# A change to a kernel

A Trainium2 kernel in raw Bass. Each change is traced through the code before it is run; then its result is given, and at the end why.

## The inputs

From the reference program:

~~~python
D_MODEL = 2048
BATCH = 1
SEQ = 256
DEPTH = 1
MIX_WIDTH = D_MODEL
DIFF_WIDTH = MIX_WIDTH // 2
MLA_WIDTH = MIX_WIDTH - DIFF_WIDTH
DH_DIFF = 64
DV_DIFF = 2 * DH_DIFF
H_DIFF = DIFF_WIDTH // DV_DIFF
QK_NOPE = 128
QK_ROPE = 64
QK_HEAD = QK_NOPE + QK_ROPE
V_MLA = 128
H_MLA = MLA_WIDTH // V_MLA
Q_LORA = 512
KV_LORA = 256
ROPE_THETA = 10000.0
D_FF = ((8 * D_MODEL + 3 * 256 - 1) // (3 * 256)) * 256
REL_BUCKETS = 32
REL_MAX_DIST = 128
Q_BLOCK = 128
EPS = 1e-6
Q_DIFF_COLS = H_DIFF * 2 * DH_DIFF
K_DIFF_COLS = H_DIFF * 2 * DH_DIFF
V_DIFF_COLS = H_DIFF * DV_DIFF
IN_COLS = Q_DIFF_COLS + K_DIFF_COLS + V_DIFF_COLS + Q_LORA + KV_LORA + QK_ROPE
N_MEM = 256
BRANCH_W = 1024
N_BRANCH = 3
CHUNK = 128
SG_GROUPS = 8
SG_GROUP_W = BRANCH_W // SG_GROUPS
SSM_GROUP_W = 16
SSM_GROUPS = BRANCH_W // SSM_GROUP_W
SSM_STATE = 64
XA_HEADS = 4
XA_HEAD_DIM = BRANCH_W // XA_HEADS
N_IN = 7 * BRANCH_W + N_BRANCH * D_MODEL
DT_MIN = 1e-3
DT_MAX = 1e-1
EIG_CLIP = 1e-4
def setup_inputs(seed=0):
    out = dict(first_inputs(seed))
    for name, value in second_inputs(seed + 1).items():
        if name != "x":
            out[name + "_2"] = value
    return out
def setup_inputs(seed=0):
    import zlib
    import numpy as np
    out = dict(_drawn_inputs(seed))
    spreads = {}
    factors = {'g_norm1': 8.0,
     'g_q_diff': 8.0,
     'g_k_diff': 8.0,
     'lambda_vecs': 8.0,
     'g_subln': 23.774,
     'g_q_a': 8.0,
     'g_kv_a': 8.0,
     'g_q_mla': 8.0,
     'g_k_mla': 8.0,
     'g_norm2': 7.068,
     'mem_norm_g_2': 41.711,
     'sg_ln_g_2': 42.456,
     'sg_ln_b_2': 64.0,
     'ssm_a_re_2': 64.0,
     'ssm_a_im_2': 26.352,
     'ssm_log_dt_2': 27.616,
     'ssm_b_re_2': 35.032,
     'ssm_b_im_2': 37.008,
     'ssm_c_re_2': 36.416,
     'ssm_c_im_2': 37.72,
     'glu_w_2': 27.0,
     'glu_b_2': 64.0,
     'pre_norm_g_2': 4.963,
     'post_norm_g_2': 8.0,
     'sg_w_2': 2.723,
     'sg_b_2': 8.0,
     'ssm_d_2': 8.0}
    for name, (base, spread) in spreads.items():
        noise = np.random.default_rng([zlib.crc32(name.encode()), seed]).standard_normal(out[name].shape)
        drawn = base * np.exp(spread * noise) if base else spread * noise
        out[name] = __import__('jax').numpy.asarray(drawn.astype(out[name].dtype))
    for name, factor in factors.items():
        out[name] = (out[name] * factor).astype(out[name].dtype)
    return out
~~~

## The kernel

This version passes the check below. Parts that the changes do not touch are left out, as marked.

~~~python
from contextlib import ExitStack, contextmanager
import numpy as np
import concourse.bass as bass
from concourse import mybir
F32 = mybir.dt.float32
F32R = mybir.dt.float32r
ALU = mybir.AluOpType
ACT = mybir.ActivationFunctionType
AXX = mybir.AxisListType.X
P = 128
SEQ = 256
TT = SEQ // P
D = 2048
KD = D // P
W = 512
# ... lines 16 to 19 left out
BW = 1024
IN2 = 7 * BW + 3 * D
SLOTS = 4
RING = 4
AW = 2 * W
LAMBDA_INIT = 0.2
# ... lines 26 to 40 left out
SMALL_DMAS = 8
S0 = "gggg"
# ... lines 43 to 46 left out
IN_ORDER = (6, 7, 0, 1, 2, 3, 4, 5)
G8 = "gggggggg"
B2 = "bbg" * 8
B7 = "gbgbgbgbgbgbgbg"
N0 = "gbgbgbgbgbgbgg"
D_EVEN = "gbgbgbgbgbgbgbgb"
D_FIRST = "ggggggggbbbbbbbb"
D_LATE = "ggggbbgbbgbbgbbg"
RING_AGAIN = (8, 9)
BY_RING = 7
QUARTERS = 4
TAU = 64
# ... lines 59 to 65 stand in the diff
          "a0", "a1", "a2", "a3", "read2", "x0", "x1", "x2", "x3", "read3", "y00", "y01", "y10", "y11", "b0", "b1", "b2", "b3",
          "m0", "m1", "m2", "m3", "m4", "m5", "m6", "m7"])
TILE = {name: k for k, name in enumerate(TILES)}
# ... lines 69 to 71 left out
class Place:
    SERIES = ("raw", "ring", "fold", "unit", "block", "chunk", "ada", "head", "norm", "tanh", "high", "link")
    def __init__(self, engine, name, link):
        self.engine, self.name, self.sem = engine, name, link
        self.n = dict.fromkeys(self.SERIES, 0)
        self.i, self.per = None, {}
    def at(self, series, ahead=0):
        v = self.n[series] + ahead
        return v if self.i is None or not self.per.get(series) else self.i * self.per[series] + v
    def step(self, series, k=1):
        self.n[series] += k
    def slot(self, series, slots):
        assert self.i is None or self.per.get(series, 0) % slots == 0
        return self.n[series] % slots
    def behind(self, start, u):
        return start + u - self.n["unit"]
    def landed(self):
        v = 16 * (self.n["raw"] // SLOTS + 1)
        return v if self.i is None else self.i * (16 * self.per["raw"] // SLOTS) + v
    def link(self, ins):
        ins.then_inc(self.sem, 1)
        self.step("link")
        self.engine.wait_ge(self.sem, self.at("link"))
    @contextmanager
    def loop(self, key, count, **per):
        if self.sem is not None:
            per["link"] = LINKS.get((self.name, key), 0)
        before = dict(self.n)
# ... lines 100 to 108 left out
def build(nc, t, out):
    ctx = ExitStack()
    with ctx:
        def sb(name, shape, dt=F32, stack=ctx):
            return stack.enter_context(nc.sbuf_tensor(name, shape, dt))
        def sem(name):
            return ctx.enter_context(nc.semaphore(name))
        sb("front", [P, 96])
        raw = sb("raw", [P, SLOTS, 2, W])
        w_hi = sb("w_hi", [P, SLOTS, 2, W], F32R)
        w_lo = sb("w_lo", [P, SLOTS, 2, W], F32R)
        x_hi = sb("x_hi", [P, KD, SEQ], F32R)
        x_lo = sb("x_lo", [P, KD, SEQ], F32R)
        kv_mem = sb("kv_mem", [P, 4096])
        mem_kT = kv_mem[:, 0:2048].rearrange("p (k t) -> p k t", t=SEQ)
        mem_v = kv_mem[:, 2048:4096].rearrange("p (a n) -> p a n", a=TT)
# ... lines 125 to 127 left out
        ident = sb("ident", [P, P])
# ... lines 129 to 133 left out
        mod_cols = sb("mod_cols", [P, 4, KD])
        comb = sb("comb", [P, 3, KD])
# ... lines 136 to 138 left out
        stats = sb("stats", [P, 12, TT])
        head_stats = sb("head_stats", [P, 64])
        lam = sb("lam", [P, 8])
# ... lines 142 to 152 left out
        def col(name, k=0, n=1):
            at = ROWS[name][0] + k
            return cols[:, at:at + n]
        with ExitStack() as ph:
# ... lines 157 to 164 stand in the diff
            lv_rows = sb("lv_rows", [P, 4, 64], stack=ph)
            rb_rows = sb("rb_rows", [32, HD], stack=ph)
            rb_wide = sb("rb_wide", [32, P], stack=ph)
            onehot = sb("onehot", [32, W], stack=ph)
            rb_line = sb("rb_line", [P, W], stack=ph)
# ... lines 170 to 234 left out
        wide_c = [prep[:, (4 + k) * BW:(5 + k) * BW] for k in range(2)]
        sgw = prep[:, BW:2 * BW].rearrange("p (g n) -> p g n", n=P)
# ... lines 237 to 239 left out
        psum = ctx.enter_context(nc.psum_tensor("psum", [P, 8, W], F32))
        line_dram = nc.dram_tensor("rel_line", (HD, P, W), F32, kind="Internal").ap()
        x1_dram = nc.dram_tensor("x1_kept", (P, TT * D), F32, kind="Internal").ap()
# ... lines 243 to 248 stand in the diff
        tile_free = [sem("tile0_free"), sem("tile1_free")]
        chunks_turned, chunks_high, chunks_taken = sem("chunks_turned"), sem("chunks_high"), sem("chunks_taken")
        ada_summed, ada_taken = sem("ada_summed"), sem("ada_taken")
        norm_asked, norm_given = sem("norm_asked"), sem("norm_given")
# ... lines 253 to 255 left out
        rows_in, mem_in, x_in, small_in, gate_b_in = (sem(n) for n in ("rows_in", "mem_in", "x_in", "small_in", "gate_b_in"))
        consts_set, c_tanh = sem("consts_set"), sem("c_tanh")
        mem_scaled, x_scaled, comb_set = sem("mem_scaled"), sem("x_scaled"), sem("comb_set")
        line_summed, line_set, line_out, bias_in = (sem(n) for n in ("line_summed", "line_set", "line_out", "bias_in"))
        heads_spread = sem("heads_spread")
        lam_dots, lam_exp = sem("lam_dots"), sem("lam_exp")
# ... lines 262 to 276 left out
        y_summed, y_squared, y_poly, y_tanh, y_set = (sem("y_" + n) for n in ("summed", "squared", "poly", "tanh", "set"))
# ... lines 278 to 282 left out
        def tok_view(x):
            return x.rearrange("(a p) n -> p a n", p=P)
        def pair(p):
            return psum[:, 2 * p:2 * p + 2, :]
        block = ctx.enter_context(nc.Block())
        @block.sync
        def _(sp):
            pl = Place(sp, "sp", None)
            views = {n: rows_view(t[n]) for n in (
                "w_ada", "w_in", "w_q_b", "w_kv_b", "w_out", "w_gate", "w_up", "w_down", "xa_wk", "xa_wv",
                "w_in_2", "glu_w", "w_branch", "w_out_2")}
            def walk(name, k, c, width=W):
# ... lines 295 to 300 stand in the diff
                    if kind == "b":
                        s = pl.slot("ring", RING)
                        sp.wait_ge(ring_used, pl.at("ring", 1))
                        sp.dma_start(ring[:, s, :], views["w_ada"][:, k, c:c + AW]).then_inc(ring_landed[s], 16)
                        pl.step("ring")
# ... lines 306 to 312 stand in the diff
                        pl.step("fold")
                    else:
                        name, k, c, width = next(src)
                        sp.dma_start(raw[:, s, :, 0:width], views[name][:, k:k + 2, bass.ds(c, width)]).then_inc(landed[s], 16)
                    pl.step("raw")
            def first_weights():
                for name, c in (("xa_wk", 0), ("xa_wv", 0), ("xa_wk", W), ("xa_wv", W)):
                    for k in range(0, KD, 2):
                        yield name, k, c, W
                for b in IN_ORDER:
# ... lines 323 to 333 stand in the diff
            load(A4)
            for b in range(3):
                load(C_Q[b], walk("w_q_b", 0, b * W, W))
            for b in range(4):
                load("g", walk("w_kv_b", 0, b * W, W))
            load(A8)
            for b in range(4):
                if b == 0:
                    load(D_FIRST[:8], walk("w_out", 0, 0, W))
                    sp.wait_ge(head_done, 2 + 16)
# ... lines 344 to 375 left out
            with pl.loop("w_out_2", 2, raw=16) as i:
                load(S0 + S0, walk("w_out_2", 0, i * 2 * W, W))
                load(S0 + S0, walk("w_out_2", 0, i * 2 * W + W, W))
            for a in range(TT):
                for h in range(2):
                    sp.wait_ge(out_set, 2 * a + h + 1)
                    sp.dma_start(tok_view(out)[:, a, h * BW:(h + 1) * BW], out_t[:, a, h * BW:(h + 1) * BW]).then_inc(stored, 16)
            sp.wait_ge(stored, 16 * 2 * TT)
        @block.tensor
# ... lines 385 to 391 stand in the diff
            pe.sem_inc(chunks_taken, 2)
            pe.sem_inc(ada_taken, 1)
            pe.sem_inc(head_done, 2)
            pe.sem_inc(tanh_used, 1)
            def turn(srcs, rows=P):
                bank = 4 + pl.slot("chunk", 2)
                pe.wait_ge(chunks_taken, pl.at("chunk", 1))
                for j, src in enumerate(srcs):
                    r = src.shape[0]
                    last = pe.transpose(psum[0:src.shape[1], bank, j * P:j * P + r], src, ident[0:r, 0:r])
                last.then_inc(chunks_turned, 1)
                pl.step("chunk")
            def turn_all(x, tiles):
                for k in range(0, tiles, 2):
                    turn([x[:, a, (k + j) * P:(k + j + 1) * P] for j in range(2) for a in range(TT)])
            def operand_ready():
                pe.wait_ge(chunks_taken, pl.at("chunk", 2))
            def banks_free():
                operand_ready()
                pe.wait_ge(pair_taken[0], (pl.n["block"] + 1) // 2 + 1)
                pe.wait_ge(pair_taken[1], pl.n["block"] // 2 + 1)
            state = {}
            def begin(hi, lo, tile, units, width=W):
                state.update(hi=hi, lo=lo, tile=tile, u=0, units=units, width=width)
            def multiply(seg):
                for kind in seg:
                    if kind != "g":
                        pl.step("fold")
                        pl.step("ring" if kind == "b" else "raw")
                        continue
                    pl.step("raw")
                    b, u, units, width = pl.slot("block", 2), state["u"], state["units"], state["width"]
                    if u == 0:
                        pe.wait_ge(pair_taken[b], pl.at("block", 0) // 2 + 1 if pl.i is None else taken_value(b))
                    pe.wait_ge(raw_used, pl.at("raw", SLOTS))
                    s = pl.slot("unit", SLOTS)
                    for a in range(TT):
                        for kk in range(2):
                            k = state["tile"] + 2 * u + kk
                            cut = slice(a * P, (a + 1) * P)
                            for n, (x, w) in enumerate(((state["hi"], w_hi), (state["lo"], w_hi), (state["hi"], w_lo))):
                                last = pe.matmul(pair(b)[:, a, 0:width], x[:, k, cut], w[:, s, kk, 0:width],
                                                 start=(u == 0 and kk == 0 and n == 0),
                                                 stop=(u == units - 1 and kk == 1 and n == 2))
                    last.then_inc(units_multiplied, 1)
                    pl.step("unit")
                    state["u"] += 1
                    if state["u"] == units:
                        pl.step("block")
            def taken_value(b):
                return pl.i * (pl.per["block"] // 2) + (pl.n["block"] // 2 + 1)
            def sum_ada():
                g = pl.n["ada"]
                if g < BY_RING:
                    pe.wait_ge(ring_used, RING + KD * (g + 1))
                elif g in RING_AGAIN:
                    pe.wait_ge(ring_used, RING + KD * (g + 1 - RING_AGAIN[0] + BY_RING))
                else:
                    pe.wait_ge(raw_used, pl.at("raw", SLOTS))
                pe.wait_ge(ada_taken, pl.at("ada", 1))
                at = sums_of(g)
                if g // 2 in (2, 5):
                    for j in range(2):
                        last = pe.matmul(psum[:, 6 + j, :], ones[:, :], at[:, j * W:(j + 1) * W], start=True, stop=True)
                else:
                    for j in range(8):
# ... lines 458 to 480 stand in the diff
                for u in range(8):
# ... lines 482 to 510 stand in the diff
                pe.wait_ge(chunks_taken, pl.at("chunk", 1))
                for j, k in enumerate((18, 8, 13, 20, 21)):
                    last = pe.transpose(psum[:, bank, j * 32:(j + 1) * 32], sm[:, k, :], ident[0:32, 0:32])
                last.then_inc(chunks_turned, 1)
                pl.step("chunk")
# ... lines 516 to 519 left out
            for n in range(1, 8):
                begin(x_hi, x_lo, 0, 8, in_width(IN_ORDER[n]))
                seg = B7 if n < 7 else G8
# ... lines 523 to 538 left out
            def turn_first():
                pe.wait_ge(ada_taken, pl.at("ada", 1))
                pe.wait_ge(chunks_taken, pl.at("chunk", 2))
# ... lines 542 to 546 left out
            def score_first():
                for s, bank in enumerate((0, 5)):
                    pe.wait_ge(head_taken, s + 1)
                    if s == 0:
                        pe.wait_ge(pair_taken[0], (pl.n["block"] + 1) // 2 + 1)
# ... lines 552 to 611 left out
            pe.wait_ge(pair_taken[0], (pl.n["block"] + 1) // 2 + 1)
            pe.wait_ge(chunks_taken, pl.at("chunk", 2))
            pe.wait_ge(head_max, 2)
            turn_diff(2)
            pe.wait_ge(pair_taken[1], pl.n["block"] // 2 + 1)
# ... lines 617 to 829 left out
            pe.wait_ge(chunks_taken, pl.at("chunk", 1))
# ... lines 831 to 847 left out
            pe.wait_ge(tile_free[0], TILE["B2"] // 2 + 1)
# ... lines 849 to 961 left out
        def _(act):
            pl = Place(act, "act", act_link)
            act.dma_start(ident[:, :], t["ident"]).then_inc(c_in, 16)
            for name, source in WIDE_ROWS.items():
# ... lines 966 to 973 stand in the diff
                        s, r = pl.slot("unit", SLOTS), pl.slot("raw", SLOTS)
                        act.wait_ge(landed[r], pl.landed())
                        act.wait_ge(units_multiplied, pl.at("unit", 1))
                        act.activation(w_hi[:, s, :, 0:width], raw[:, r, :, 0:width], ACT.Copy).then_inc(hi_ready, 1)
                        pl.step("unit")
                    pl.step("raw")
            def high(hi, scales=None, shifts=None, bank=None):
                c = pl.slot("chunk", 2)
                act.wait_ge(chunks_turned, pl.at("chunk", 1))
                if bank is None:
                    bank = 4 + c
                else:
                    act.wait_ge(chunks_taken, pl.at("chunk", 1))
                if scales is None:
                    src = psum[:, bank, :]
                else:
# ... lines 990 to 993 left out
                    src = turned[:, c, :]
                act.activation(hi, src.rearrange("p (k t) -> p k t", t=SEQ), ACT.Copy).then_inc(chunks_high, 1)
                pl.step("chunk")
            def high_all(hi, tiles, scale=None, shift=None):
                for k in range(0, tiles, 2):
                    high(hi[:, k:k + 2, :], scale and [scale(k), scale(k + 1)], shift and [shift(k), shift(k + 1)])
            def high_and_split(hi, kinds, scale=None, shift=None):
                for k in range(0, KD, 2):
                    high(hi[:, k:k + 2, :], scale and [scale(k), scale(k + 1)], shift and [shift(k), shift(k + 1)], 4 + k // 2 % 4)
                    split(kinds)
            def skip_chunks(n):
                pl.step("chunk", n)
            def all_multiplied():
                act.wait_ge(units_multiplied, pl.at("unit", SLOTS))
            def copy_out(dst, beyond, width=W):
                p = pl.slot("block", 2)
# ... lines 1010 to 1015 stand in the diff
            def tanh_out(dst, beyond):
                p = pl.slot("block", 2)
                act.wait_ge(units_multiplied, pl.at("unit", SLOTS - beyond))
                act.wait_ge(tanh_used, pl.at("tanh", 1))
                act.activation(dst, pair(p), ACT.Tanh, scale=0.5).then_inc(tanh_ready, 1)
                pl.step("tanh")
            def mean_square(x, junk, slot):
                for a in range(TT):
                    last = act.activation(junk[a], x[:, a, :], ACT.Square, accum_out=stats[:, slot, a:a + 1])
                    if a == 0:
                        pl.link(last)
                last.then_inc(norm_asked, 1)
# ... lines 1028 to 1077 stand in the diff
                return proj[:, :, b * W:b * W + in_width(b)]
            def evicted():
                act.wait_ge(pair_taken[0], taken_count(0))
                act.wait_ge(pair_taken[1], taken_count(1))
            def square_latent():
                for slot, lo, hi in ((3, 3072, 3584), (4, 3584, 3840)):
                    for a in range(TT):
                        last = act.activation(squares[:, a, 0:hi - lo], proj[:, a, lo:hi], ACT.Square, accum_out=stats[:, slot, a:a + 1])
# ... lines 1086 to 1088 left out
            def square_heads(a):
                act.activation(squares[:, a, :], proj[:, a, 0:D], ACT.Square).then_inc(qk_squared, 1)
            def high_latent(k):
                high(c_hi[:, k:k + 2, :], [col("g_q_a", k + j) if k < 4 else col("g_kv_a", k - 4 + j) for j in range(2)])
            def take_weights(s, dst, h):
                act.wait_ge(head_wT, h)
                act.activation(dst, psum[:, 4 * s, :], ACT.Copy).then_inc(head_wT_taken, 1)
            def begin_diff(ahead):
                for s in range(2):
# ... lines 1098 to 1100 left out
                    act.activation(stT[:, s, 0, SEQ:2 * SEQ], psum[:, bank, SEQ:2 * SEQ], ACT.Identity,
                                   scale=col("g_k_diff")).then_inc(head_taken, 1)
# ... lines 1103 to 1112 left out
            for n in range(1, 8):
                width = in_width(IN_ORDER[n])
# ... lines 1115 to 1142 left out
            def square_out():
                for s in range(2):
                    take_weights(s, stT[:, s, 1, :], pl.at("head", s + 1))
                for s in range(2):
                    act.wait_ge(head_out, pl.at("head", s + 1))
                    for a in range(TT):
                        last = act.activation(staged[:, s, 4 + a, :], psum[:, 4 * s + 3, a * P:(a + 1) * P], ACT.Square,
                                              scale=P ** -0.5, accum_out=stats[:, 5 + s, a:a + 1])
                    last.then_inc(norm_asked, 1)
            def high_diff(i):
                for s in range(2):
                    act.wait_ge(head_oT, pl.at("head", s + 1))
                    pl.link(act.activation(turned[:, s, 0:SEQ], psum[:, 4 * s + 3, 256:512], ACT.Identity, scale=comb[:, 2, 0:1]))
                    act.activation(x_hi[:, i * 2 + s:i * 2 + s + 1, :], turned[:, s, 0:SEQ].unsqueeze(1), ACT.Copy).then_inc(head_high, 1)
# ... lines 1157 to 1216 left out
            def high_mla(i):
                for s in range(2):
                    act.wait_ge(head_oT, pl.at("head", s + 1))
                    act.activation(x_hi[:, i * 2 + 8 + s:i * 2 + 9 + s, :], psum[:, 4 * s + 1, 256:512].unsqueeze(1),
                                   ACT.Copy).then_inc(head_high, 1)
# ... lines 1222 to 1242 left out
            for b in range(4):
                seg = D_FIRST if b == 0 else D_LATE if b == 2 else D_EVEN
# ... lines 1245 to 1256 left out
            def ffn_body(seg, at=None):
                split(seg + seg + S0)
                if at is not None:
                    high_hidden(at)
                    act.wait_ge(chunks_turned, pl.at("chunk", 0))
# ... lines 1262 to 1452 left out
            act.wait_ge(units_multiplied, first + BR0_END + SLOTS)
# ... lines 1454 to 1465 left out
            for k in range(4):
                act.activation(yb_hi[:, 2 * k:2 * k + 2, :], uT[:, 2 * k:2 * k + 2, :], ACT.Copy, scale=0.5).then_inc(yb_high, 1)
            up_to(204)
            branch_gate()
            for b in range(2):
                up_to(212 + 4 * b)
                act.wait_ge(glu_summed, b + 1)
                act.activation(th, th, ACT.Tanh, scale=0.5).then_inc(tanh_ready, 1)
# ... lines 1474 to 1476 left out
            act.wait_ge(units_multiplied, first + BR2_END + SLOTS)
# ... lines 1478 to 1480 left out
            act.wait_ge(units_multiplied, first + GLU_END + SLOTS)
# ... lines 1482 to 1491 left out
            for b in range(4):
                split("g" * max(0, first + min(F_END + 8 * b + 8 + LEAD, OUT_END) - pl.n["unit"]))
                p = pl.slot("block", 2)
                act.wait_ge(units_multiplied, first + F_END + 8 * b + 8 + SLOTS)
# ... lines 1496 to 1502 left out
        def _(dve):
            pl = Place(dve, "dve", dve_link)
            link = pl.link
            def work(seg, width=W):
                for kind in seg:
                    r = pl.slot("raw", SLOTS)
                    if kind == "g":
                        s = pl.slot("unit", SLOTS)
                        dve.wait_ge(hi_ready, pl.at("unit", 1))
                        dve.tensor_tensor(w_lo[:, s, :, 0:width], raw[:, r, :, 0:width], w_hi[:, s, :, 0:width].bitcast(F32),
                                          ALU.subtract).then_inc(raw_used, 1)
                        pl.step("unit")
                    else:
                        g, k = pl.n["fold"] // KD, pl.n["fold"] % KD
                        to, c = sums_of(g), c_act[:, 2, k:k + 1]
                        if kind == "b":
                            s = pl.slot("ring", RING)
                            src = ring[:, s, :]
                            dve.wait_ge(ring_landed[s], 16 * (pl.n["ring"] // RING + 1))
                            dve.wait_ge(ring_used, pl.at("ring", RING))
                            before = g - 1 if g < BY_RING else g
                        else:
                            src = raw[:, r, :, :].rearrange("p a n -> p (a n)")
                            dve.wait_ge(landed[r], pl.landed())
                            dve.wait_ge(raw_used, pl.at("raw", SLOTS))
                            before = g
                        if k:
                            last = dve.scalar_tensor_tensor(to, src, c, to, ALU.mult, ALU.add)
                        else:
                            if before > 0:
                                dve.wait_ge(ada_summed, before)
                            last = dve.tensor_scalar(to, src, c, None, ALU.mult)
                        pl.step("fold")
                        if kind == "b":
                            last.then_inc(ring_used, 1)
                            pl.step("ring")
                            continue
                        last.then_inc(raw_used, 1)
                    pl.step("raw")
            def take_ada(g):
                dve.wait_ge(ada_summed, g + 1)
                if g // 2 in (2, 5):
                    c = g % 2 * AW
                    row = gate_row[:, c:c + AW].rearrange("p (a n) -> p a n", a=2)
                    dve.tensor_tensor(row, psum[:, 6:8, :], row, ALU.add).then_inc(ada_taken, 1)
                else:
                    m, c = {0: 0, 1: 1, 3: 2, 4: 3}[g // 2], g % 2 * 8
                    dve.tensor_tensor(mod_cols[:, m, c:c + 8], psum[:, 6, 0:8], b_cols[:, 8 * g:8 * g + 8], ALU.add).then_inc(ada_taken, 1)
            def low(hi, lo, from_turned=False, bank=None):
                c = pl.slot("chunk", 2)
                src = turned[:, c, :] if from_turned else psum[:, 4 + c, :]
                dve.wait_ge(chunks_high, pl.at("high", 1))
                dve.tensor_tensor(lo, src.rearrange("p (k t) -> p k t", t=SEQ), hi.bitcast(F32), ALU.subtract).then_inc(chunks_taken, 1)
                pl.step("chunk")
                pl.step("high")
# ... lines 1558 to 1564 left out
            def plain(copies):
                c = pl.slot("chunk", 2)
                dve.wait_ge(chunks_turned, pl.at("chunk", 1))
                for dst, lo, n in copies:
                    last = dve.tensor_copy(dst, psum[:, 4 + c, lo:lo + n])
                last.then_inc(chunks_taken, 1)
                pl.step("chunk")
            plain([(col("c", 0, KD), 0, KD)])
            dve.wait_ge(c_tanh, 1)
# ... lines 1574 to 1612 stand in the diff
                cut = slice(64 * g, 64 * g + 64)
                dve.tensor_scalar(sm[:, 3, cut], sm[:, 2, cut], ldt[:, g:g + 1], None, ALU.mult)
                last = dve.tensor_scalar(sm[:, 4, cut], sm[:, 1, cut], ldt[:, g:g + 1], None, ALU.mult)
            link(last)
            link(dve.tensor_scalar(row(5), row(4), 1.0 / (2 * np.pi), ROUND, ALU.mult, ALU.add))
            link(dve.tensor_scalar(row(5), row(5), ROUND, None, ALU.subtract))
            link(dve.scalar_tensor_tensor(row(6), row(5), -TWO_PI[0], row(4), ALU.mult, ALU.add))
# ... lines 1620 to 1626 stand in the diff
            dve.scalar_tensor_tensor(row(12), row(7), 2.0, row(11), ALU.mult, ALU.mult)
            dve.scalar_tensor_tensor(row(13), row(7), 1.0, row(11), ALU.add, ALU.mult)
            link(dve.tensor_tensor(row(14), row(9), row(9), ALU.mult))
            link(dve.scalar_tensor_tensor(row(15), row(14), 2.0, row(13), ALU.mult, ALU.mult))
            dve.tensor_tensor(row(16), row(12), row(15), ALU.subtract)
# ... lines 1632 to 1639 left out
            link(dve.tensor_tensor(row(20), row(20), row(21), ALU.add))
            link(dve.tensor_tensor(row(20), row(20), row(22), ALU.mult))
            dve.tensor_tensor(row(21), row(17), row(2), ALU.mult)
# ... lines 1643 to 1652 stand in the diff
                for slot, lo, hi in ((3, 3072, 3584), (4, 3584, 3840)):
                    for a in range(TT):
                        last = dve.tensor_scalar(proj[:, a, lo:hi], proj[:, a, lo:hi], stats[:, slot, a:a + 1], None, ALU.mult)
# ... lines 1656 to 1664 left out
            def stage_diff(i, s, ahead=0):
                dve.wait_ge(norm_given, heads_given + i + ahead + 1)
                if i + ahead:
                    dve.wait_ge(head_turned, 2 * (i + ahead - 1) + s + 1)
                for n in range(2):
                    h = 2 * (i + ahead) + s
                    src = proj[:, :, 1024 * n + P * h:1024 * n + P * (h + 1)].rearrange("p a (c d) -> p a c d", c=2)
# ... lines 1672 to 1685 left out
            for n in range(1, 8):
                seg, width = B7 if n < 7 else G8, in_width(IN_ORDER[n])
                if n == 1:
                    work(seg[:4])
                    c = pl.slot("chunk", 2)
                    dve.wait_ge(chunks_turned, pl.at("chunk", 1))
                    dve.tensor_copy(ssm_cols[:, :, :].rearrange("p k j -> p (k j)"), psum[:, 4 + c, 0:160]).then_inc(chunks_taken, 1)
# ... lines 1693 to 1732 left out
            def take_out(s, h, from_turned, dst, src):
                dve.wait_ge(head_high, h)
                dve.tensor_tensor(dst, src.unsqueeze(1), from_turned, ALU.subtract).then_inc(head_done, 1)
# ... lines 1736 to 1749 left out
            def scale_diff():
                for s in range(2):
                    dve.wait_ge(norm_given, pl.at("norm", s + 1))
# ... lines 1753 to 1832 left out
            dve.wait_ge(norm_given, pl.at("norm", 2))
# ... lines 1834 to 1908 left out
            for b in range(4):
                seg = D_FIRST if b == 0 else D_LATE if b == 2 else D_EVEN
# ... lines 1911 to 2411 left out
        def _(pool):
# ... lines 2413 to 2417 left out
            for name, (at, n) in ROWS.items():
                if name in WIDE_ROWS:
                    continue
                src = t[lines.get(name, name)]
# ... lines 2422 to 2599 left out
~~~

## The check

Each version is built for the chip and then run in the instruction-level simulator with its race detector on. The run must end, and the outputs must be finite and agree with the reference within bounds. A version can fail by a data race, a semaphore race, a deadlock, NaN or inf, wrong values, a read of memory that it has not written, or a refusal by the build. The simulator fills memory that was never written with NaN and refuses most reads of bytes that still belong to an earlier tile.

## Change 1, to the kernel above

~~~diff
--- before.py
+++ after.py
@@ -59,7 +59,10 @@
 PHASE_BLOCKS = SEQ // TAU
 LEAD = 4
 DOWN2 = 40
-DOWN1_END = 32 + 64 + 10 + 32 + 6 * 16 + 4 * 12
+MEM_UNITS = 4 * (D // 2 // P)
+MEM_ORDER = "bbbbbbbb" + "gggg" + "bbbbbbbb" + "bbg" * 24 + "gggg" + "bbbb"
+MEM_SUMS = {8: 0, 16: 1, 22: 2, 28: 3}
+DOWN1_END = 64 + 10 + 32 + 6 * 16 + 4 * 12
 XG_END, BR0_END, BR2_END, GLU_END, F_END, OUT_END = 112, 160, 208, 216, 264, 296
 TILES = (["bx0", "bx1", "bx2", "bx3", "B0", "B1", "B2", "B3", "C0", "C1", "C2", "C3", "G0", "G1", "z0", "z1", "z2", "z3",
           "read0", "q0", "q1", "s0", "w0", "s1", "q2", "o0", "w1", "s2", "q3", "o1", "w2", "s3", "o2", "w3", "o3", "read1",
@@ -157,8 +160,8 @@
             x_tok = sb("x_tok", [P, TT, D], stack=ph)
             m_tok = sb("m_tok", [P, TT, D], stack=ph)
             ring = sb("ring", [P, RING, AW], stack=ph)
-            k_tok = sb("k_tok", [P, TT, BW], stack=ph)
-            junk0 = sb("junk0", [P, D], stack=ph)
+            mem_T = sb("mem_T", [P, KD, SEQ], stack=ph)
+            k_tok = m_tok[:, 0, :].rearrange("p (a n) -> p a n", a=TT)
             acc_b = sb("acc_b", [P, AW], stack=ph)
             b_rows = sb("b_rows", [96, P], stack=ph)
             v_rows = sb("v_rows", [NROWS, P], stack=ph)
@@ -243,6 +246,7 @@
         landed = [sem(f"landed{i}") for i in range(SLOTS)]
         ring_landed = [sem(f"ring_landed{i}") for i in range(RING)]
         ring_used = sem("ring_used")
+        mem_used = sem("mem_used")
         raw_used, hi_ready, units_multiplied = sem("raw_used"), sem("hi_ready"), sem("units_multiplied")
         pair_taken = [sem("pair0_taken"), sem("pair1_taken")]
         tile_full, tile_high = sem("tile_full"), sem("tile_high")
@@ -295,6 +299,16 @@
                 while True:
                     yield name, k, c, width
                     k += 2
+            def load_mem(seg, src):
+                for kind in seg:
+                    if kind == "b":
+                        load("b")
+                        continue
+                    s = pl.slot("raw", SLOTS)
+                    sp.wait_ge(mem_used, pl.at("raw", 1))
+                    name, k, c, width = next(src)
+                    sp.dma_start(raw[:, s, :, :], views[name][:, k:k + 2, c:c + width]).then_inc(landed[s], 16)
+                    pl.step("raw")
             def load(seg, src=None):
                 for kind in seg:
                     k, c = pl.n["fold"] % KD, pl.n["fold"] // KD * AW
@@ -306,7 +320,10 @@
                         pl.step("fold")
                         continue
                     s = pl.slot("raw", SLOTS)
-                    sp.wait_ge(raw_used, pl.at("raw", 1))
+                    if pl.i is None and pl.n["raw"] < MEM_UNITS + SLOTS:
+                        sp.wait_ge(mem_used, pl.at("raw", 1))
+                    else:
+                        sp.wait_ge(raw_used, pl.at("raw", 1))
                     if kind == "a":
                         sp.dma_start(raw[:, s, :, :].rearrange("p a n -> p (a n)"),
                                      views["w_ada"][:, k, c:c + AW]).then_inc(landed[s], 16)
@@ -323,11 +340,8 @@
                     for k in range(0, KD, 2):
                         yield "w_in", k, b * W, in_width(b)
             ahead = first_weights()
-            load("bbbbgggg", ahead)
-            load("b" * KD)
-            for m in range(3):
-                load(B2, ahead)
-            load(G8 + N0, ahead)
+            load_mem(MEM_ORDER, ahead)
+            load("gggg" + N0, ahead)
             for b in range(1, 6):
                 load(B7, ahead)
             load("gbgbgb" + "g" * 9, ahead)
@@ -385,7 +399,8 @@
         def _(pe):
             pl = Place(pe, "pe", None)
             pe.sem_inc(units_multiplied, SLOTS)
-            pe.sem_inc(raw_used, SLOTS)
+            pe.sem_inc(raw_used, SLOTS + MEM_UNITS)
+            pe.sem_inc(mem_used, SLOTS)
             pe.sem_inc(ring_used, RING)
             pe.sem_inc(pair_taken[0], 1)
             pe.sem_inc(pair_taken[1], 1)
@@ -458,23 +473,40 @@
                         last = pe.matmul(psum[:, 6, j:j + 1], at[:, j * P:(j + 1) * P], ones[:, 0:1], start=True, stop=True)
                 last.then_inc(ada_summed, 1)
                 pl.step("ada")
+            def turn_chunk(x, before, u, ready=None):
+                if u >= 4:
+                    pe.wait_ge(chunks_taken, 2 + before + u - 3)
+                if ready:
+                    ready(u)
+                for j in range(2):
+                    for a in range(TT):
+                        last = pe.transpose(psum[:, 4 + u % 4, (2 * j + a) * P:(2 * j + a + 1) * P],
+                                            x[:, a, (2 * u + j) * P:(2 * u + j + 1) * P], ident[:, :])
+                last.then_inc(chunks_turned, 1)
+                pl.step("chunk")
+            def multiply_mem(units):
+                for _ in range(units):
+                    n = pl.n["raw"]
+                    u, b, r = n % 8, pl.slot("block", 2), pl.slot("raw", SLOTS)
+                    if u == 0:
+                        pe.wait_ge(pair_taken[b], pl.n["block"] // 2 + 1)
+                    pe.wait_ge(landed[r], pl.landed())
+                    for a in range(TT):
+                        for kk in range(2):
+                            last = pe.matmul(pair(b)[:, a, :], mem_T[:, 2 * u + kk, a * P:(a + 1) * P], raw[:, r, kk, :],
+                                             start=(u == 0 and kk == 0), stop=(u == 7 and kk == 1))
+                    last.then_inc(mem_used, 1)
+                    pl.step("raw")
+                    if u == 7:
+                        pl.step("block")
+                    if n + 1 in MEM_SUMS and MEM_SUMS[n + 1] < 3:
+                        sum_ada()
             def turn_and_multiply(x, kinds, ready=None, between=None):
                 before = pl.n["chunk"]
                 operand_ready()
                 pe.wait_ge(ada_taken, pl.at("ada", 1))
-                def turn_chunk(u):
-                    if u >= 4:
-                        pe.wait_ge(chunks_taken, 2 + before + u - 3)
-                    if ready:
-                        ready(u)
-                    for j in range(2):
-                        for a in range(TT):
-                            last = pe.transpose(psum[:, 4 + u % 4, (2 * j + a) * P:(2 * j + a + 1) * P],
-                                                x[:, a, (2 * u + j) * P:(2 * u + j + 1) * P], ident[:, :])
-                    last.then_inc(chunks_turned, 1)
-                    pl.step("chunk")
                 for u in range(4):
-                    turn_chunk(u)
+                    turn_chunk(x, before, u, ready)
                 if between:
                     between()
                 begin(x_hi, x_lo, 0, 8)
@@ -482,29 +514,32 @@
                     pe.wait_ge(chunks_taken, 2 + before + u + 1)
                     multiply(kinds[u] if isinstance(kinds, list) else kinds)
                     if u + 4 < 8:
-                        turn_chunk(u + 4)
+                        turn_chunk(x, before, u + 4, ready)
             pe.wait_ge(c_in, 16 * 2)
             turn([v_rows[0:KD, :]])
             pe.wait_ge(consts_set, 3)
             pe.wait_ge(rows_in, 16 * ROW_DMAS)
             pe.wait_ge(wide_rows_in, 16 * len(WIDE_ROWS))
             turn([b_rows[:, :], v_rows[:, :]])
+            pe.wait_ge(mem_in, 16)
+            operand_ready()
+            before_mem = pl.n["chunk"]
+            for u in range(4):
+                turn_chunk(m_tok, before_mem, u)
+            for u in range(8):
+                pe.wait_ge(chunks_taken, 2 + before_mem + u + 1)
+                multiply_mem(1)
+                if u + 4 < 8:
+                    turn_chunk(m_tok, before_mem, u + 4)
             pe.wait_ge(small_in, 16 * SMALL_DMAS)
             pe.wait_ge(heads_spread, 1)
             pe.matmul(psum[:, 7, :], rb_wide[:, :], onehot[:, :], start=True, stop=True).then_inc(line_summed, 1)
-            multiply("b" * KD)
-            pe.wait_ge(mem_scaled, 2)
-            turn_all(m_tok, KD)
+            multiply_mem(20)
+            multiply(MEM_ORDER.replace("g", ""))
             sum_ada()
-            operand_ready()
-            for m in range(3):
-                begin(x_hi, x_lo, 0, 8)
-                multiply(B2)
-                sum_ada()
-            begin(x_hi, x_lo, 0, 8)
-            multiply(G8[:4])
+            pe.wait_ge(line_set, 1)
             pe.wait_ge(x_scaled, 2)
-            turn_and_multiply(x_tok, ["gb"] * 6 + ["g"] * 2, between=lambda: multiply(G8[4:]))
+            turn_and_multiply(x_tok, ["gb"] * 6 + ["g"] * 2, between=lambda: multiply_mem(4))
             def turn_steps():
                 pe.wait_ge(steps_set, 1)
                 bank = 4 + pl.slot("chunk", 2)
@@ -966,8 +1001,9 @@
                 at, n = ROWS[name]
                 act.dma_start(v_rows[at:at + n, :], t[source].rearrange("(k n) -> k n", n=P)).then_inc(
                     c_in if name == "c" else wide_rows_in, 16)
+                if name == "c":
+                    act.dma_start(m_tok[:, :, :], tok_view(t["mem_2"])).then_inc(mem_in, 16)
             act.dma_start(b_rows[:, :], t["b_ada"].rearrange("(k n) -> k n", n=P)).then_inc(wide_rows_in, 16)
-            act.dma_start(m_tok[:, :, :], tok_view(t["mem_2"])).then_inc(mem_in, 16)
             def split(seg, width=W):
                 for kind in seg:
                     if kind == "g":
@@ -1010,6 +1046,13 @@
                 act.wait_ge(units_multiplied, pl.at("unit", SLOTS - beyond))
                 act.activation(dst, pair(p)[:, :, 0:width], ACT.Copy).then_inc(pair_taken[p], 1)
                 pl.step("block")
+            def copy_mem(dst, block):
+                p = pl.slot("block", 2)
+                act.wait_ge(mem_used, SLOTS + 8 * (block + 1))
+                for a in range(TT):
+                    last = act.activation(dst[:, a, :], pair(p)[:, a, :], ACT.Copy, scale=stats[:, 0, a:a + 1])
+                last.then_inc(pair_taken[p], 1)
+                pl.step("block")
             def taken_count(p):
                 n = pl.n["block"]
                 return (n + 1 - p) // 2 + 1
@@ -1028,50 +1071,46 @@
                 pl.step("norm")
             act.wait_ge(chunks_taken, 2 + 1)
             act.activation(c_act[:, 0, :], col("c", 0, KD), ACT.Tanh, scale=0.5).then_inc(c_tanh, 1)
+            skip_chunks(2)
+            act.wait_ge(chunks_taken, 2 + 2)
+            for u in range(8):
+                act.wait_ge(chunks_turned, pl.at("chunk", 1))
+                for j in range(2):
+                    last = act.activation(mem_T[:, 2 * u + j, :], psum[:, 4 + u % 4, j * SEQ:(j + 1) * SEQ], ACT.Identity,
+                                          scale=col("mem_g", 2 * u + j))
+                last.then_inc(chunks_taken, 1)
+                pl.step("chunk")
+                if u == 0:
+                    act.dma_start(x_tok[:, :, :], tok_view(t["x"])).then_inc(x_in, 16)
             act.wait_ge(mem_in, 16)
-            mean_square(m_tok, [junk0[:, :], junk0[:, :]], 0)
-            act.dma_start(x_tok[:, :, :], tok_view(t["x"])).then_inc(x_in, 16)
-            act.wait_ge(norm_given, 1)
-            for a in range(TT):
-                act.activation(m_tok[:, a, :], m_tok[:, a, :], ACT.Copy, scale=stats[:, 0, a:a + 1]).then_inc(mem_scaled, 1)
+            spread = x_hi[:, :, :].rearrange("p (a k) t -> p a (k t)", a=TT)
+            squared = [spread[:, a, :] for a in range(TT)]
+            mean_square(m_tok, squared, 0)
             act.wait_ge(small_in, 16 * SMALL_DMAS)
             act.activation(ldt[:, :], ldt[:, :], ACT.Exp).then_inc(dt_ready, 1)
-            skip_chunks(2)
-            act.wait_ge(chunks_taken, 2 + 2)
-            high_all(x_hi, KD, lambda k: col("mem_g", k))
             act.wait_ge(x_in, 16)
             act.wait_ge(norm_asked, 1)
-            mean_square(x_tok, [junk0[:, :], junk0[:, :]], 1)
-            split(S0)
+            mean_square(x_tok, squared, 1)
             act.wait_ge(lam_dots, 1)
             act.activation(lam[:, 2:4], lam[:, 0:2], ACT.Exp).then_inc(lam_exp, 1)
             act.wait_ge(norm_given, 2)
             for a in range(TT):
                 act.activation(x_tok[:, a, :], x_tok[:, a, :], ACT.Copy, scale=stats[:, 1, a:a + 1]).then_inc(x_scaled, 1)
-            split(S0 + S0)
-            copy_out(k_tok[:, :, 0:W], 4)
-            split(S0 + S0)
-            copy_out(mem_v[:, :, 0:W], 4)
-            split(S0 + S0)
-            copy_out(k_tok[:, :, W:2 * W], 4)
-            split(S0)
+            copy_mem(k_tok[:, :, 0:W], 0)
             act.wait_ge(angles_set, 1)
             act.activation(sm[:, 7, :], sm[:, 3, :], ACT.Tanh, scale=0.5)
             act.activation(sm[:, 8, :], sm[:, 6, :], ACT.Sin)
             act.activation(sm[:, 9, :], sm[:, 6, :], ACT.Sin, scale=0.5).then_inc(sines_set, 1)
+            copy_mem(mem_v[:, :, 0:W], 1)
+            copy_mem(k_tok[:, :, W:2 * W], 2)
+            pl.step("raw", MEM_UNITS)
             act.wait_ge(comb_set, 1)
-            xa_end = pl.n["unit"] + SLOTS
-            split("ggg")
-            act.wait_ge(units_multiplied, xa_end)
             for k in range(0, KD, 2):
                 high(x_hi[:, k:k + 2, :], [comb[:, 0, k + j:k + j + 1] for j in range(2)], [mod_cols[:, 0, k + j:k + j + 1] for j in range(2)],
                      4 + k // 2 % 4)
-                if k == 0:
-                    split("g")
-                elif k == 4:
-                    copy_out(mem_v[:, :, W:2 * W], 4)
-                elif k > 4:
-                    split("g" if k < 14 else "")
+                split("g" if k < 12 else "gg" if k == 12 else "")
+                if k == 6:
+                    copy_mem(mem_v[:, :, W:2 * W], 3)
             skip_chunks(1 + 4)
             act.wait_ge(chunks_taken, pl.at("chunk", -3))
             def cols_of(b):
@@ -1574,39 +1613,21 @@
             dve.wait_ge(chunks_taken, pl.at("chunk", 2))
             link(dve.scalar_tensor_tensor(c_act[:, 1, :], c_act[:, 0, :], 1.0, col("c", 0, KD), ALU.add, ALU.mult))
             link(dve.tensor_scalar(c_act[:, 2, :], c_act[:, 1, :], 0.5, None, ALU.mult))
-            work("bbbb")
+            work("b" * 6)
             plain([(b_cols[:, :], 0, 96), (cols[:, KD:], P + KD, NROWS - KD)])
             dve.wait_ge(chunks_taken, pl.at("chunk", 2))
             link(dve.tensor_scalar(comb[:, 2, 0:1], col("g_subln"), 1.0 - LAMBDA_INIT, None, ALU.mult))
-            work("bbbb")
-            dve.wait_ge(line_summed, 1)
-            dve.tensor_copy(rb_line[:, :], psum[:, 7, :]).then_inc(line_set, 1)
+            pl.step("chunk", 8)
+            work("b" * 4)
+            dve.wait_ge(small_in, 16 * SMALL_DMAS)
             lv = lv_rows[:, :, :].rearrange("p (a b) n -> p a b n", b=2)
             link(dve.tensor_tensor(lv[:, :, 0, :], lv[:, :, 0, :], lv[:, :, 1, :], ALU.mult))
             dve.tensor_reduce(lam[:, 0:2], lv[:, :, 0, :], AXX, ALU.add).then_inc(lam_dots, 1)
             def row(k):
                 return sm[:, k, :]
-            for k in range(0, KD, 2):
-                work("b")
-                low(x_hi[:, k:k + 2, :], x_lo[:, k:k + 2, :], True)
-            work("bbg" * 2)
-            take_ada(0)
+            work("b" * 6)
             pl.step("norm", 2)
-            work("bbg" * 6)
-            work("bbg" * 2)
-            take_ada(1)
-            pl.step("block", 4)
-            dve.wait_ge(lam_exp, 1)
-            link(dve.tensor_tensor(lam[:, 4:5], lam[:, 2:3], lam[:, 3:4], ALU.subtract))
-            link(dve.tensor_scalar(lam[:, 5:6], lam[:, 4:5], LAMBDA_INIT, -1.0, ALU.add, ALU.mult))
-            work("bbg" * 6)
-            work("bbg" * 2)
-            take_ada(2)
-            work("bbg" * 6)
-            work(S0)
-            take_ada(3)
-            dve.wait_ge(ada_taken, 1 + 4)
-            dve.scalar_tensor_tensor(comb[:, 0, :], mod_cols[:, 1, :], 1.0, col("g_norm1", 0, KD), ALU.add, ALU.mult).then_inc(comb_set, 1)
+            work("b" * 4)
             dve.wait_ge(dt_ready, 1)
             link(dve.tensor_scalar(row(2), row(0), -1e-4, None, ALU.min))
             for g in range(2):
@@ -1620,7 +1641,16 @@
             link(dve.scalar_tensor_tensor(row(6), row(5), -TWO_PI[1], row(6), ALU.mult, ALU.add))
             link(dve.scalar_tensor_tensor(row(6), row(5), -TWO_PI[2], row(6), ALU.mult, ALU.add))
             dve.tensor_scalar(row(6), row(6), 3.1415925, -3.1415925, ALU.min, ALU.max).then_inc(angles_set, 1)
-            work(S0)
+            work("b" * 4)
+            take_ada(0)
+            dve.wait_ge(line_summed, 1)
+            dve.tensor_copy(rb_line[:, :], psum[:, 7, :]).then_inc(line_set, 1)
+            work("b" * 4)
+            dve.wait_ge(lam_exp, 1)
+            link(dve.tensor_tensor(lam[:, 4:5], lam[:, 2:3], lam[:, 3:4], ALU.subtract))
+            link(dve.tensor_scalar(lam[:, 5:6], lam[:, 4:5], LAMBDA_INIT, -1.0, ALU.add, ALU.mult))
+            work("b" * 8)
+            take_ada(1)
             dve.wait_ge(sines_set, 1)
             link(dve.tensor_scalar(row(10), row(7), -1.0, 1.0, ALU.mult, ALU.add))
             link(dve.reciprocal(row(11), row(10)))
@@ -1643,10 +1673,17 @@
             link(dve.tensor_tensor(row(23), row(16), row(1), ALU.mult))
             link(dve.tensor_tensor(row(21), row(21), row(23), ALU.subtract))
             dve.tensor_tensor(row(21), row(21), row(22), ALU.mult).then_inc(steps_set, 1)
-            work("ggg")
+            work("b" * 16)
+            take_ada(2)
+            work("b" * 12)
+            pl.step("block", 4)
+            pl.step("raw", MEM_UNITS)
+            take_ada(3)
+            dve.wait_ge(ada_taken, 1 + 4)
+            dve.scalar_tensor_tensor(comb[:, 0, :], mod_cols[:, 1, :], 1.0, col("g_norm1", 0, KD), ALU.add, ALU.mult).then_inc(comb_set, 1)
             for k in range(0, KD, 2):
                 low(x_hi[:, k:k + 2, :], x_lo[:, k:k + 2, :], True)
-                work({2: "b", 4: "b", 12: "g", 14: ""}.get(k, "gb"))
+                work("bg" if k < 12 else "g")
             dve.wait_ge(gate_b_in, 16)
             def scale_latent():
                 dve.wait_ge(norm_given, pl.at("norm", 2))
~~~

### Trace

1. Hunks in order.
- Constants: `MEM_UNITS`, `MEM_ORDER` and `MEM_SUMS` are added. `DOWN1_END` drops by 32.
- SBUF: `mem_T` replaces `k_tok` and `junk0`; `k_tok` becomes a view of `m_tok[:, 0, :]`.
- Semaphore `mem_used` is added.
- SP: `load_mem` is added, `load` gates on `mem_used` for early raws, and the load order changes.
- PE: seeds change; `turn_chunk` is hoisted; `multiply_mem` (fp32 from `raw`, pairs 0/1) is added; the opening is rewritten.
- ACT: the `m_tok` load is earlier. Chunks 2 to 9 go to `mem_T`, squares go into `x_hi`, and `copy_mem` is added.
- DVE: 64 folds are regrouped around the small work; the `low` calls for mem are gone.

2. Space and shapes. `k_tok` (2·1024·4 = 8192 B) and `junk0` (8192 B) leave; `mem_T` (16·256·4 = 16384 B) enters at the same place, so `acc_b` keeps its offset. `m_tok[:, 0, :]` has 2048 columns and splits as 2×1024. `spread` is 2×2048 over contiguous `x_hi`, in bounds.

3. Load counts. `MEM_ORDER` has 4+24+4 = 32 g and 8+8+48+4 = 68 b. SP then adds "gggg"+N0: g = 44, b = 74. The old order gave 4+24+8+8 = 44 and 4+16+48+6 = 74, so later loads line up. DVE folds before its x loop: 6+4+6+4+4+4+8+16+12 = 64, then 6 more, 70 as before. PE steps 68+6 = 74 b where it used to step 70. Does that shift a wait? The printed PE waits compute from `pl.n["ada"]`, raw, chunk and block; `sum_ada` uses constants such as `RING + KD * (g + 1)`. PE's ring and fold counts feed no printed wait, so the extra 4 does nothing visible.

4. Raw slots. Raw n waits `mem_used >= n+1`, with seed 4: n=4 needs 5 (unit 0 done), n=31 needs 32 (28 done), n=35 needs 36 (all 32). n=36 goes to `raw_used >= 37`; its seed is 4+32 = 36, so DVE's first low part satisfies it. PE's first x unit steps raw to 33 and waits 33+4 = 37: the same event. ACT and DVE both step raw by 32, so slot 0 and `landed` value 16·9 = 144 follow. Each `landed[r]` has one DMA in flight, so 16 per load is unambiguous.

5. `chunks_taken` now has two incrementers. The seed is 2; DVE takes chunks 0 and 1, giving 4. ACT waits `2 + 2` before its eight increments, 5 to 12. DVE's next `low` waits for `chunks_high`, which ACT raises only later. The increments are therefore totally ordered, and a wait cannot be met by the wrong one.

6. Mem transposes. `before_mem` = 2. `operand_ready` waits for 4, so banks 4 and 5 are free. u=4 waits 2+2+1 = 5 (bank 4 read by ACT); u=7 waits 8. Unit u waits 5+u, so both `mem_T` rows 2u and 2u+1 are written; ScalarE is FIFO and the increment is on the later activation. `col("mem_g")` comes from DVE's second `plain`, covered by the wait for 4. PE waits `mem_in` for `m_tok`.

7. Banks. The line matmul goes to bank 7 after unit 7 waited for 12, so ACT has left it. `sum_ada` for g=0 writes bank 6 inside unit 7, after the same wait. x transposes reach bank 7 after `line_set` and bank 6 after `ada_taken >= 5`, which is `take_ada(3)`. Pair use: block 2 waits `pair_taken[0] >= 2`, block 3 `pair_taken[1] >= 2`, x block 4 `pair_taken[0] >= 3`. `copy_mem` for blocks 0, 1, 2 supplies them. ACT reads pair p while PE writes the other pair. `start` falls once per bank group, each group in its own 2 KiB bank, which fits the PSUM page of the Trainium skill: two groups open at once in the same bank × quadrant cannot both use `first_mm`.

8. Could the opening deadlock? Ring load r needs r−3 folds.
- Units 0 to 3 load with only 4 folds done. With them PE turns all eight mem chunks, so ACT reaches `dt_ready` with no further load.
- DVE stops at `dt_ready` with 20 folds; load 19 lies before g5, and g4 needs only unit 0.
- g7 follows b 23, needing 20 folds. PE then sums g=0 (16 folds), and `take_ada(0)` at 24 folds proceeds.
- g15 follows b 39, needing 36 folds. `take_ada(1)` sits exactly after fold 36, and sum 1 needs 32.
- g21 follows b 51, needing 48. Sum 2 needs 48 folds; `take_ada(2)` is at 52. It needs units 16 to 21, hence `copy_mem` block 0, hence `norm_given` 2.
- Sum 3 needs 64 folds; b 63 comes after g26, which needs unit 22 done.

DVE's fold 32 waits `ada_summed` 1, fold 48 waits 2: both already held.

9. Norm engine. Its lines are left out. `line_set` moves later: could that engine wait there before giving norms? `line_set` needs `line_summed`, `take_ada(0)` and `dt_ready`, none of which needs `norm_given`. That route closes either way.

10. x phase. PE turns chunks 0 to 3, then `multiply_mem(4)` on loaded units 28 to 31, without any ACT high. This raises `mem_used` to 36, freeing raws 32 to 35 for ACT's splits and letting `copy_mem` block 3 at k=6 pass its wait of 4+32. ACT splits 6+2 = 8; DVE works 6+2 = 8 g; PE multiplies 8. ACT's `high` at k=8 needs PE's u=0 unit, which DVE has fed. b 68 follows g36, available after the first low part. No cycle.

11. Scratch. Squares of mem and x both land in `x_hi`; `act.wait_ge(norm_asked, 1)` separates them, and `norm_given` 2 separates them from the later highs. Nothing reads `x_hi` meanwhile. Two fp32 operands for the matmul match what `sum_ada` already feeds it; moving width is 512, within the TensorE page's limit.

12. Aliased `k_tok`. `copy_mem` writes it at `mem_used >= 12`, after all mem transposes in PE order, and ACT's own read of `m_tok` precedes `norm_given`. PE's wait on `pair_taken[0] >= 3` for x block 4 orders both halves before later reads. The open question is whether a later tensor over `m_tok`, such as `proj`, is written before the `k_tok` transposes. Placement and those transposes are in left-out lines. The five skipped chunks, `skip_chunks(1 + 4)`, fit one steps chunk and four for `k_tok`, and DVE takes the steps chunk in pass n=1. If `proj` lies over `x_tok` and `m_tok`, the first 8 KiB of `m_tok` would be columns 192 to 2239 of its second half. Blocks 6 and 7 are evicted first, and block 0 only after PE finished pass n=2. The printed lines show no conflict.

13. Values. `mem_T` carries gain only; the per-token factor `stats[:, 0, a]` is applied at eviction, where partitions are tokens, which commutes with the product. Destination order k, v, k, v matches `first_weights`. Unit-based constants fall by 32 through `DOWN1_END`.

14. Weighing. No printed line yields a fault. The riskiest new access is `copy_mem` into the `m_tok` bytes, closed by `act.wait_ge(mem_used, SLOTS + 8 * (block + 1))`. The remaining risk is an unseen overlay or wait. The forecast is a pass.

Verdict before the run: it passes the check (chance of passing: 79 in 100).

### Result

The version passed the check. It also gave the right result on a Trainium2 chip.

## Why change 1 passed

A near version deadlocked:

~~~text
DeadlockException: Deadlock detected!
simulate(): machine quiescent with 46 timeline(s) still parked — deadlock:
  core 0 I-12297: parked on SemWait { wait: SyncWait { sync_type: semaphore, id: 102, ant_name: Some("landed2"), wait_mode: sem_ge_imm, wait_value: Some(512), wait_reg: None }, receive_overhead_ns: 4 }
  core 0 I-15589: parked on SemWait { wait: SyncWait { sync_type: semaphore, id: 111, ant_name: Some("hi_ready"), wait_mode: sem_ge_imm, wait_value: Some(79), wait_reg: None }, receive_overhead_ns: 7 }
[cut]
~~~

From that version to this one:

~~~diff
--- before.py
+++ after.py
@@ -342,5 +342,5 @@
             ahead = first_weights()
             load_mem(MEM_ORDER, ahead)
-            load(N0, ahead)
+            load("gggg" + N0, ahead)
             for b in range(1, 6):
                 load(B7, ahead)
~~~

The change splits the weight loads between a new list and the old ones, so it could most easily break in a load count. The rule comes from the code: SP must issue every raw load that the consumers count.

Up to the last `w_in` unit, they use 4·8 = 32 units of `xa_wk` and `xa_wv`, then 8·8 = 64 of `w_in`: 96. SP issues 32 g in `MEM_ORDER`, 4+8 in `load("gggg" + N0, ahead)`, five `B7` of 8, then 3+9: 32+12+40+12 = 96. The `gggg` also keeps SP four raw slots ahead.

The near version has `load(N0, ahead)`, so 92. The last four `w_in` units are never loaded, and everything from `load(A4)` on arrives four raw positions early. Its message shows a wait for `landed2` at 512 = 16·32. If that is a straight-line `pl.landed()`, it is raw 126, slot 2. `hi_ready` at 79 is DVE's wait for unit 78; 126 − 78 = 48 fits 32 memory units plus likely 16 "a" loads. Likely ACT waits for a load that SP has not issued, and DVE waits behind ACT. SP's own wait is cut from the message.

The near version was not run on a chip. This version gave the right result there.

The trace in hindsight. The forecast was right. Step 3 decided it: "g = 44, b = 74" recounts as 32+12 and 68+6, equal to the old 4+24+8+8 and 4+16+48+6, and this is the very count that the near version misses by four. Step 10 uses the same four loads as "raws 32 to 35"; DVE's first fold there is b 64, already in `MEM_ORDER`, so the b in front of g in "bg" does not block. Step 9 rested on left-out lines of the norm engine, and step 12 on a guessed layout of `proj`. The pass settles both doubts for the simulator, and the chip's right result shows no harm there.

To carry over. When a change regroups a prefetch list, add up the loads per kind up to the next list and compare them with the units that the consumers count, look-ahead included: a list a few loads short can stall much later, in code that was not edited.
